# A change to a kernel

A Trainium2 kernel in raw Bass. Each change is traced through the code before it is run; then its result is given, and at the end why.

## The inputs

From the reference program:

~~~python
D_MODEL = 1024
BATCH = 1
SEQ = 512
DEPTH = 2
DEC_BATCH = 8
DEC_SEQ = 16
PAST_LEN = 256
CHUNK = 64
N_A = DEPTH // 2
N_B = DEPTH - N_A
HEAD_A = 64
H_A = D_MODEL // HEAD_A
LORA_DECAY = 64
LORA_AAA = 64
LORA_GATE = 128
HEAD_B = 64
H_B = D_MODEL // HEAD_B
D_B = H_B * HEAD_B
D_FF = -(-8 * D_MODEL // (3 * 256)) * 256
QBLK = 128
RMS_EPS = 1e-5
GN_EPS = 64e-5
SCALE = HEAD_B ** -0.5
F32 = jnp.float32
kernel_name = 'rwkv7_fox_yoco_stream_step'
_drawn_inputs = setup_inputs
def setup_inputs(seed: int = 0) -> dict:
    key = jax.random.key(seed)
    ks = iter(jax.random.split(key, 48))
    nrm = lambda shape, scale: scale * jax.random.normal(next(ks), shape, jnp.float32)
    uni = lambda shape, lo, hi: jax.random.uniform(next(ks), shape, jnp.float32, lo, hi)
    D = D_MODEL
    return {
        'x_prompt': nrm((BATCH, SEQ, D), 1.0),
        'x_sample': nrm((DEC_BATCH, DEC_SEQ, D), 1.0),
        'state_shift': nrm((N_A, DEC_BATCH, D), 1.0),
        'state_wkv': nrm((N_A, DEC_BATCH, H_A, HEAD_A, HEAD_A), 0.5),
        'cache_k': nrm((DEC_BATCH, PAST_LEN, H_B, HEAD_B), 1.0),
        'cache_v': nrm((DEC_BATCH, PAST_LEN, H_B, HEAD_B), 1.0),
        'cache_logf': jax.nn.log_sigmoid(uni((DEC_BATCH, PAST_LEN, H_B), 1.0, 4.0)),
        'ln1_g': 1.0 + nrm((DEPTH, D), 0.02),
        'ln2_g': 1.0 + nrm((DEPTH, D), 0.02),
        'w_gate': nrm((DEPTH, D, D_FF), D ** -0.5),
        'w_up': nrm((DEPTH, D, D_FF), D ** -0.5),
        'w_down': nrm((DEPTH, D_FF, D), D_FF ** -0.5),
        'mu': uni((N_A, 6, D), 0.0, 1.0),
        'w_r': nrm((N_A, D, D), D ** -0.5),
        'w_k': nrm((N_A, D, D), D ** -0.5),
        'w_v': nrm((N_A, D, D), D ** -0.5),
        'w_o': nrm((N_A, D, D), D ** -0.5),
        'w0': uni((N_A, D), -5.0, 1.0),
        'w1': nrm((N_A, D, LORA_DECAY), D ** -0.5),
        'w2': nrm((N_A, LORA_DECAY, D), 0.1 * LORA_DECAY ** -0.5),
        'a0': nrm((N_A, D), 0.5),
        'a1': nrm((N_A, D, LORA_AAA), D ** -0.5),
        'a2': nrm((N_A, LORA_AAA, D), 0.1 * LORA_AAA ** -0.5),
        'g1': nrm((N_A, D, LORA_GATE), D ** -0.5),
        'g2': nrm((N_A, LORA_GATE, D), LORA_GATE ** -0.5),
        'k_k': 0.85 + nrm((N_A, D), 0.02),
        'k_a': 1.0 + nrm((N_A, D), 0.02),
        'r_k': nrm((N_A, H_A, HEAD_A), 0.1),
        'lnx_g': 1.0 + nrm((N_A, D), 0.02),
        'lnx_b': nrm((N_A, D), 0.02),
        'kv_g': 1.0 + nrm((D,), 0.02),
        'w_kvf': nrm((D, 2 * D_B + H_B), D ** -0.5),
        'b_f': uni((H_B,), 1.0, 4.0),
        'w_q': nrm((N_B, D, D_B), D ** -0.5),
        'w_ob': nrm((N_B, D_B, D), D_B ** -0.5),
        'final_g': 1.0 + nrm((D,), 0.02),
    }
def setup_inputs(seed=0):
    import zlib
    import numpy as np
    out = dict(_drawn_inputs(seed))
    spreads = {}
    factors = {'ln2_g': 2.987,
     'w1': 8.0,
     'w2': 8.0,
     'k_k': 8.794,
     'k_a': 2.703,
     'lnx_g': 4.817,
     'lnx_b': 4.442,
     'kv_g': 2.771,
     'final_g': 8.655,
     'cache_k': 3.299,
     'cache_v': 2.954,
     'cache_logf': 8.0}
    for name, (base, spread) in spreads.items():
        noise = np.random.default_rng([zlib.crc32(name.encode()), seed]).standard_normal(out[name].shape)
        drawn = base * np.exp(spread * noise) if base else spread * noise
        out[name] = __import__('jax').numpy.asarray(drawn.astype(out[name].dtype))
    for name, factor in factors.items():
        out[name] = (out[name] * factor).astype(out[name].dtype)
    return out
~~~

## The kernel

This version passes the check below. Parts that the changes do not touch are left out, as marked.

~~~python
import numpy as np
D = 1024
P = 128
NF = D // P
TP = 512
NS = 8
TS = 16
T = TP + NS * TS
HALF = T // 2
NT = T // P
NPT = TP // P
HD = 64
# ... lines 13 to 33 left out
def tables():
# ... lines 35 to 38 left out
    row, col = np.arange(P)[:, None], np.arange(P)[None, :]
# ... lines 40 to 84 left out
def build(nc, src, dst):
# ... lines 86 to 88 left out
    MUL, ADD, SUB, MAX = ALU.mult, ALU.add, ALU.subtract, ALU.max
# ... lines 90 to 167 left out
    bk = rec("bk", [2, T])
    s_v = Space(rec.at, 229344)("s_v", [T])
# ... lines 170 to 182 left out
    ra = rec("ra", [2, 2, T])
# ... lines 184 to 236 left out
    def col(name, k):
        n = VECTORS.index(name)
        return vec[:, n, k:k + 1]
    ident = tab("ident")
    def pair_of(bank, rows=P, n=HALF):
# ... lines 242 to 245 left out
    def S(name):
        if name not in semaphores:
            semaphores[name] = nc.alloc_semaphore(name)
        return semaphores[name]
# ... lines 250 to 252 left out
    def take(key, bank, width=1):
        waits = sorted({owner[b] for b in range(bank, bank + width) if owner[b] is not None})
        place[key] = (bank, uses[bank], waits)
        uses[bank] += 1
        for b in range(bank, bank + width):
            owner[b] = (bank, uses[bank])
    def claim(pe, key):
        for bank, n in place[key][2]:
# ... lines 261 to 264 left out
    def filled(eng, key):
        bank, n, _ = place[key]
        eng.wait_ge(bank_filled[bank], n + 1)
        return bank
    def read(ins, key):
        ins.then_inc(bank_read[place[key][0]], 1)
    def emptied(eng, key):
        bank, n, _ = place[key]
        eng.wait_ge(bank_read[bank], n + 1)
    def emptied_at(*key):
        bank, n, _ = place[key]
        return bank_read[bank], n + 1
    def filled_at(*key):
        bank, n, _ = place[key]
# ... lines 279 to 283 left out
    C_R, C_L, C_K, C_V, C_O = (first_of[w] for w in ("w_r", "w_lora", "w_k", "w_v", "w_o"))
# ... lines 285 to 287 left out
    def lin_plan(c, n=4):
        flipped = C_KV <= c < C_F
        for q in range(n):
            take(("lin", c, q), (c + flipped) % 2 * 4 + q)
    RING_SLOT, RING_BEFORE, RING_LOADS = {}, {}, {}
    newest, loads = [None, None], [0, 0]
    for c in range(len(stream)):
        if c != C_L:
            at = (c + (C_K <= c < C_O)) % 2
# ... lines 297 to 310 left out
    def rms_plan(j, c):
        take(("rms", j), 2 if c % 2 and c != C_KV else 6, 2)
    def ffn_plan(l):
        for part, tiles in enumerate(FFT):
# ... lines 315 to 318 left out
            for mc in range(D // CW):
                for q in range(4):
                    take(("down", l, part, mc, q), (mc % 2) * 4 + q)
    take(("rms", 0), 6, 2)
    for c in range(C_R, C_L):
        if c - C_R >= 2:
            take(("low", c - C_R - 2), c % 2 * 4 + 2, 2)
        lin_plan(c)
    take(("low", 2), 2, 2)
    for c in range(C_K, C_V):
        lin_plan(c)
    for c in range(C_V, C_O):
        lin_plan(c, 3)
        if c == C_V:
            take(("zw", 0), 2, 2)
            take(("za", 0), 6, 2)
        if c == C_V + 1:
            take(("ss", 0), 6, 2)
# ... lines 337 to 342 left out
            STEPS[3 * (n + 1) + j].append((step, n))
    for k, step, hh in ((4, "s_from", 0), (6, "s_pre", 0), (7, "s_u", 0), (9, "s_out", 0), (11, "s_state", 0)):
        STEPS[k].append((step, hh))
    def tile_of(f):
        return 0 <= f < NF
# ... lines 348 to 354 stand in the diff
    for u in range(NT):
        gram_plan(0, u)
    for i in range(NF + 1):
        for k in range(SLOTS if i < NF else LAST_SLOTS):
            if tile_of(i):
                phase, n = PHASES[k]
                for part in PARTS:
                    if phase == "add":
                        for hh in range(2):
                            take(("add", i, part, hh, n), 2 * part + hh)
                    else:
                        take((phase, i, part, n), 2 * part + (phase == "off"))
            if tile_of(i + 1) and k == 0:
                take(("zw", i + 1), 4, 2)
                take(("za", i + 1), 6, 2)
            if tile_of(i) and k == 1:
                take(("bk_tok", i, 0), 4)
                take(("bk_tok", i, 1), 5)
            if tile_of(i + 1) and k == 1:
                take(("ss", i + 1), 6, 2)
            if tile_of(i) and k == 2:
                take(("bk_tok", i, 2), 5)
            if tile_of(i - 1):
                for step, n in STEPS[k]:
                    if step == "out":
                        take(("y", i - 1, n), 5)
                        take(("state", i - 1, n), 6)
                    elif step in ("pre", "u"):
                        take((step, i - 1, n), 4)
                    elif step == "s_state":
                        for g, bank in enumerate((4, 7)):
                            take(("s_state", i - 1, g), bank)
                    else:
                        take((step, i - 1), 5 if step == "s_out" else 7)
            if tile_of(i) and k == 10:
                take(("bonus", i), 7)
            if tile_of(i + 1) and FIRST_GRAM <= k < FIRST_GRAM + NT:
                gram_plan(i + 1, k - FIRST_GRAM)
            if i < NF and tile_of(i - 2) and k in OUTPUT_AT:
# ... lines 394 to 402 stand in the diff
        take(("lin", C_O + 1, q), 4 + q)
    for c in range(C_O + 2, C_O + 4):
        for q in range(4):
            take(("lin", c, q), (c + 1) % 2 * 4 + q)
# ... lines 407 to 413 left out
    take(("f",), 6, 2)
# ... lines 415 to 442 left out
        bank = place[first][0]
# ... lines 444 to 451 left out
    for j in range(NTURNS + 5):
        for i in turn(j):
            if score_col(i):
                take_beside(("score", i), ("score", i - 1))
            else:
                take(("score", i), j % 2 * 2 + (UNITS[i][2] if is_sample(i) else 0), 1 if is_sample(i) else 2)
        for i in turn(j - 3):
            if is_sample(i) and UNITS[i][2]:
                take_beside(out_key(i), out_key(i - 1))
            elif out_key(i) not in place:
                take(out_key(i), 7 if is_sample(i) else 6)
        for i in turn(j - 2):
            take(("prob", i), *prob_banks(i))
        for i in o_t_of(j - 4):
            if UNITS[i][2]:
                take_beside(("o_t", i), ("o_t", i - 1))
            else:
                take(("o_t", i), 7)
# ... lines 470 to 472 left out
    take(("rms", 4), 6, 2)
# ... lines 474 to 492 left out
    def load_chunk(sp, c):
# ... lines 494 to 497 left out
        sp.dma_start(raw[:, slot, 0:n], src[w][i]).then_inc(S(f"raw{slot}_in"), 16)
    def load_lora(sp):
        w, i, _ = stream[C_L]
        sp.wait_ge(S("normed"), NF)
        sp.dma_start(lora_raw[:, :, :].rearrange("p k n -> p (k n)"), src[w][i]).then_inc(S("lora_in"), 16)
    chunk_end = {C_L: filled_at("low", 2)}
    for c in list(range(C_R, C_L)) + list(range(C_K, C_V)) + list(range(C_O, C_O + 4)) + list(range(C_KV, C_KV + 4)) \
            + list(range(C_Q, C_Q + 4)) + list(range(C_OB, C_OB + 4)):
        chunk_end[c] = filled_at("lin", c, 3)
    for c in list(range(C_V, C_O)) + list(range(C_KV + 4, C_KV + 8)):
# ... lines 508 to 517 left out
    user_end = {"w": filled_at("low", 0), "a": filled_at("low", 1), "g": filled_at("low", 2),
                "r": chunk_end[C_L - 1], "k": chunk_end[C_V - 1], "v": chunk_end[C_O - 1], "o": chunk_end[C_O + 3],
# ... lines 520 to 555 left out
    LAST_CHUNKS = {"r": C_L - 1, "k": C_V - 1, "o": C_O + 3, "ffn0_raw": C_GU[0][0] + 1, "kv_raw": C_KV + 1, "q": C_OB - 1,
# ... lines 557 to 590 left out
    def pe_part(pe, c, user, ks, qs):
        hi, lo = chunk_views(c)
        xh, xl = x_of(user)
        for k in ks:
            if k == 0:
                pe.wait_ge(S("w_lo_made"), made(c))
                for q in qs:
                    claim(pe, ("lin", c, q))
            wait_split(pe, user, k)
            for q in qs:
                mt, t0 = q // 2, q % 2 * HALF
                mm = three(pe, ps[:, place[("lin", c, q)][0], 0:HALF], hi[:, k, mt * P:(mt + 1) * P],
                           lo[:, k, mt * P:(mt + 1) * P], xh[:, k, t0:t0 + HALF], xl[:, k, t0:t0 + HALF], k == 0, k == NF - 1)
                if k == NF - 1:
                    fill(mm, ("lin", c, q))
# ... lines 606 to 641 left out
        bank = claim(pe, key)
# ... lines 643 to 653 left out
        before = [u for u in USERS[:use[user]] if x_of(u)[0] is x_of(user)[0]]
# ... lines 655 to 705 left out
        bank = claim(pe, ("rms", j))
# ... lines 707 to 710 left out
    def dve_square_sum(dve, j, k0, k1, sq, tmp):
        for k in range(max(1, k0), k1):
# ... lines 713 to 715 left out
            dve.tensor_tensor(tmp[:, :], sq[:, 0, :] if k == 1 else tmp[:, :], sq[:, k % 2, :], ADD).then_inc(S("summed"), 1)
    def dve_rms(dve, j, chain, inv, tmp, tmp2):
        bank = filled(dve, ("rms", j))
# ... lines 719 to 831 left out
                        read(dve.tensor_tensor(gate_t[:, q, :], ps[:, bank, 0:HALF], rms_inv[:, t0:t0 + HALF], MUL), ("lin", cg, q))
# ... lines 833 to 850 left out
                        read(dve.tensor_tensor(hid, ps[:, bank, 0:HALF], e, MUL), ("lin", cg + 1, q))
# ... lines 852 to 856 left out
                        read(dve.scalar_tensor_tensor(e, e, 1.0, ps[:, place[("lin", cg, q)][0], 0:HALF], ADD, MUL), ("lin", cg, q))
# ... lines 858 to 861 left out
                        read(dve.tensor_tensor(gate_h[:, q % 2, :], ps[:, bank, 0:HALF], e, MUL), ("lin", cg + 1, q))
# ... lines 863 to 890 left out
        bank = filled(dve, key)
# ... lines 892 to 970 left out
        bank = filled(act, key)
# ... lines 972 to 984 left out
    def dve_first(dve, chain):
# ... lines 986 to 988 left out
        dve.tensor_scalar(one_minus_mu[:, :, :], vec[:, mu0:mu0 + 6, :], -1.0, 1.0, MUL, ADD).then_inc(S("one_minus_mu_made"), 1)
# ... lines 990 to 992 left out
        for k in range(NF + 2):
            if k < NF:
                dve.scalar_tensor_tensor(xn[:, k, :, 1:], by_streams(h[:, k, :]), col("ln1_0", k), by_streams(rms_inv0[:, :]), MUL, MUL)
                dve.scalar_tensor_tensor(xn[:, k, 1:NG - NS, 0], h[:, k, TS - 1:TP - 1:TS], col("ln1_0", k),
# ... lines 997 to 1016 left out
        dve.tensor_scalar(low_g[:, :], low_g[:, :], 0.5, 0.5, MUL, ADD).then_inc(S("low_g_made"), 1)
        dve.wait_ge(S("tables_in"), 16 * 2)
        chain(dve.tensor_scalar(half_w0a0[:, :, :], vec[:, VECTORS.index("w0"):VECTORS.index("w0") + 2, :], 0.5, None, MUL))
        chain(dve.tensor_scalar(one_minus_ka[:, :], vec[:, VECTORS.index("k_a"), :], -1.0, 1.0, MUL, ADD))
# ... lines 1021 to 1037 left out
    def dve_mix(dve, mi, k):
        e = NF * mi + k
        dve.wait_ge(S("kept"), e + 1)
        dve.scalar_tensor_tensor(by_streams(mix_at(e)), xn[:, k, :, 0:TS], col(f"mu{MIXES[mi][1]}", k), by_streams(mix_at(e)),
                                 MUL, ADD).then_inc(S("mixed"), 1)
# ... lines 1043 to 1059 left out
    def pe_first(pe):
# ... lines 1061 to 1069 left out
        for c in range(C_V, C_O):
# ... lines 1071 to 1080 left out
    def flat_pair(bank, n=T):
        return ps[:, bank:bank + 2, :].rearrange("p b n -> p (b n)")[:, 0:n]
    def rec_free(eng):
        eng.wait_ge(*chunk_end[C_O - 1])
        for q in range(3):
            emptied(eng, ("lin", C_O - 1, q))
# ... lines 1087 to 1110 left out
            if tile_of(i + 1) and FIRST_GRAM <= k < FIRST_GRAM + NT:
                pe_grams(pe, i + 1, k - FIRST_GRAM)
            if tile_of(i - 2) and k in OUTPUT_AT:
                pe_output(pe, i - 2, OUTPUT_AT[k])
    def pe_last_round(pe):
# ... lines 1116 to 1134 stand in the diff
            pe.matmul(ps[:, bank, 0:2 * P], ident, table[:, 0:2 * P], start=True, stop=True)
    def pe_logits(pe, f):
        pe.wait_ge(S("low_wa2_in"), 16 * (f + 1))
        if f == 0:
# ... lines 1139 to 1149 left out
        bank = claim(pe, ("ss", f))
# ... lines 1151 to 1153 left out
    def pe_grams(pe, f, u):
# ... lines 1155 to 1163 left out
        for hh, bank in enumerate(banks):
            rows = slice(hh * HD, (hh + 1) * HD)
            pe.matmul(ps[:, bank, 0:P], ra[rows, f % 2, A_OF, at], bk[rows, 0, at], start=True, stop=True)
        for hh, bank in enumerate(banks):
            rows = slice(hh * HD, (hh + 1) * HD)
            pe.matmul(ps[:, bank, P:2 * P], bk[rows, 0, at], ra[rows, f % 2, R_OF, at], start=True, stop=True)
        for hh, bank in enumerate(banks):
            rows = slice(hh * HD, (hh + 1) * HD)
            mm = pe.matmul(ps[:, bank, 2 * P:4 * P].rearrange("p (a t) -> p a t", a=2), bk[rows, 1, at],
                           ra[rows, f % 2, :, at], start=True, stop=True)
            fill(mm, ("gram", f, hh, u))
    def pe_key_tokens(pe, f, k):
        for j in ((0, 1) if k == 1 else (2,)):
            bank = claim(pe, ("bk_tok", f, j))
            for n in range(2 * j, min(2 * j + 2, NT)):
                for q in range(2):
                    at = (n % 2 * 2 + q) * P
                    mm = pe.transpose(ps[:, bank, at:at + P], bk[:, q, n * P:(n + 1) * P], ident)
# ... lines 1182 to 1184 left out
        bank = claim(pe, ("bonus", f))
# ... lines 1186 to 1241 left out
    def pe_states(pe, f, k):
# ... lines 1243 to 1251 left out
        for step, n in STEPS[k]:
            ts = slice(n * P, (n + 1) * P)
            if step == "pre":
# ... lines 1255 to 1257 left out
                pe.matmul(ps[:, bank, 0:P], ra[:, b, A_OF, ts], state_p[:, :, :], start=True, stop=False)
# ... lines 1259 to 1267 left out
            elif step == "out":
                in_y, in_state = claim(pe, ("y", f, n)), claim(pe, ("state", f, n))
                pe.matmul(ps[:, in_y, 0:P], ra[:, b, R_OF, ts], state_p[:, :, :], start=True, stop=False)
# ... lines 1271 to 1279 left out
            elif step == "s_from":
                bank = claim(pe, ("s_from", f))
                for s in range(NS):
                    for hh in range(2):
                        rows = slice(hh * HD, (hh + 1) * HD)
                        mm = pe.matmul(ps[rows, bank, s * 2 * TS:(s + 1) * 2 * TS].rearrange("p (q t) -> p q t", q=2), state_s[rows, s, :],
                                       ra[rows, b, :, TP + s * TS:TP + (s + 1) * TS], start=True, stop=True)
# ... lines 1287 to 1310 left out
            else:
# ... lines 1312 to 1314 left out
                for q in range(2):
                    for g, bank in enumerate(banks):
                        rows = slice(g * HD, (g + 1) * HD)
                        for hh in range(2):
                            out = ps[hh * HD:(hh + 1) * HD, bank, 0:HALF_STATES].rearrange("p (s i) -> p s i", s=NS // 2)
                            mm = pe.matmul(out, bk_tok[rows, b, SAMPLE, q, hh * HD:(hh + 1) * HD], spread[rows, q, hh, :, :],
                                           start=q == 0, stop=q == 1)
# ... lines 1322 to 1328 stand in the diff
            bank = claim(pe, ("y_t", f))
            for t in range(NT):
                mm = pe.transpose(flat_pair(bank)[:, t * P:(t + 1) * P], k_t[:, f, t * P:(t + 1) * P], ident)
            fill(mm, ("y_t", f))
        elif step == "sv_t":
            pe.wait_ge(S("sv_made"), f + 1)
            bank = claim(pe, ("sv_t", f))
            for t in range(NT):
                mm = pe.transpose(flat_pair(bank)[:, t * P:(t + 1) * P], bonus_v(f)[:, t * P:(t + 1) * P], ident)
            fill(mm, ("sv_t", f))
        else:
            pe.wait_ge(S("low_g2_in"), 16 * (f + 1))
            bank = claim(pe, ("zg", f))
            for b in range(2):
                mm = pe.matmul(ps[:, bank + b, 0:HALF], low_g2[:, f % 3, :], low_g[:, b * HALF:(b + 1) * HALF], start=True, stop=True)
            fill(mm, ("zg", f))
    def act_rec(act, i, chain):
        for k in range(SLOTS):
# ... lines 1347 to 1358 left out
            if tile_of(i - 1):
                act_states(act, i - 1, k)
# ... lines 1361 to 1364 left out
            if i == NF - 1 and k >= SLOTS - 5:
                act_x_hi(act, "o", k - (SLOTS - 5), r_t[:, k - (SLOTS - 5), :], emptied_at("zg", k - (SLOTS - 5)))
            if i == NF - 1 and k == SLOTS - 3:
                filled(act, ("s_state", NF - 2, 1))
                make_hi(act, C_O)
# ... lines 1370 to 1376 left out
    def act_last_round(act, chain):
        f, done = NF - 1, NF - 2
        act_x_hi(act, "o", NF - 3, r_t[:, NF - 3, :], emptied_at("zg", NF - 3))
        for k in range(1, LAST_SLOTS):
            if k == LAST_SLOTS - 1:
                make_hi(act, C_O + 1)
# ... lines 1383 to 1394 stand in the diff
        act_square(act, f)
        act_roots(act, NF, f, chain)
        act_x_hi(act, "o", f, r_t[:, f, :], (S("last_output_made"), 1))
    def act_key_tokens(act, f, k):
# ... lines 1399 to 1404 left out
        bank = filled(act, ("bonus", f))
# ... lines 1406 to 1408 left out
    def act_scaled(act, f):
        act.wait_ge(S("var_made"), f + 1)
        bank = filled(act, ("y_t", f))
        read(act.activation(r_t[:, f, :], flat_pair(bank), ACT.Identity, scale=col("lnx_g", f), bias=col("lnx_b", f)), ("y_t", f))
# ... lines 1413 to 1419 left out
    def act_roots(act, f, done, chain):
        if tile_of(f):
            act.preload_act_table_set("natural_log_exp_and_others")
        if done is not None and tile_of(done):
            act.wait_ge(S("var_made"), done + 1)
# ... lines 1425 to 1429 left out
        if done is not None and tile_of(done):
# ... lines 1431 to 1466 left out
    def act_states(act, f, k):
        for step, n in STEPS[k]:
            if step == "u":
                bank = filled(act, ("u", f, n))
                if n:
                    filled(act, ("y", f, n - 1))
                read(act.activation(u_tok[:, :, :], ps[:, bank, 0:P].rearrange("p (h i) -> p h i", h=2), ACT.Copy), ("u", f, n))
            elif step == "out":
                bank = filled(act, ("y", f, n))
                read(act.activation(k_t[:, f, n * P:(n + 1) * P], ps[:, bank, 0:P], ACT.Copy), ("y", f, n))
            elif step == "s_from":
                bank = filled(act, ("s_from", f))
                if f:
                    filled(act, ("s_out", f - 1))
                read(act.activation(s_from[:, :, :].rearrange("p q (s t) -> p q s t", s=NS),
                                    ps[:, bank, 0:2 * NS * TS].rearrange("p (s q t) -> p q s t", s=NS, q=2), ACT.Copy), ("s_from", f))
            elif step == "s_u":
                bank = filled(act, ("s_u", f))
                if f:
                    act.wait_ge(S("spread_made"), f)
                read(act.activation(su_tok[:, :, :], ps[:, bank, 0:P].rearrange("p (h i) -> p h i", h=2), ACT.Copy), ("s_u", f))
            elif step == "s_out":
                bank = filled(act, ("s_out", f))
                read(act.activation(k_t[:, f, TP:T], ps[:, bank, 0:P], ACT.Copy), ("s_out", f))
# ... lines 1491 to 1498 left out
    def pool_rec(pool, i, chain):
        for k in range(SLOTS):
# ... lines 1501 to 1506 left out
            if tile_of(i - 1) and k == 6:
# ... lines 1508 to 1510 left out
                if f >= 2:
                    filled(pool, ("sv_t", f - 2))
# ... lines 1513 to 1536 left out
    def pool_prepare(pool, f, k, chain):
# ... lines 1538 to 1540 left out
        elif k == 7:
# ... lines 1542 to 1545 left out
            chain(pool.tensor_scalar(gate_a[:, :], gate_a[:, :], col("k_a", f), one_minus_ka[:, f:f + 1], MUL, ADD))
            pool.tensor_tensor(k_t[:, f, :], k_t[:, f, :], gate_a[:, :], MUL).then_inc(S("k_made"), 1)
        elif k == 9:
# ... lines 1549 to 1552 left out
            pool.tensor_tensor(bk[:, 1, :], k_t[:, f, :], e_neg[:, :], MUL).then_inc(S("k_decayed"), 1)
        elif k in (12, 15):
# ... lines 1555 to 1557 left out
            pool.tensor_tensor(ra[:, f % 2, R_OF, at], r_t[:, f, at], c_mid[:, at], MUL).then_inc(S("r_made"), 1)
    def dve_rec(dve, i, chain):
        for k in range(SLOTS):
# ... lines 1561 to 1568 left out
            if tile_of(i - 2):
                if k == 0:
                    dve_sums(dve, i - 2, chain)
                elif k == 1:
                    dve_centre(dve, i - 2, chain)
                elif k == 3:
                    dve_variance(dve, i - 2)
            if tile_of(i - 1):
                dve_states(dve, i - 1, k, chain)
            if tile_of(i - 2) and k == 8:
                dve_normed(dve, i - 2)
            if tile_of(i - 2) and k == 12:
                dve_bonus(dve, i - 2)
# ... lines 1582 to 1584 left out
                dve_grams(dve, i + 1, k - FIRST_GRAM)
            if tile_of(i - 2) and k in (17, 19):
                dve_output(dve, i - 2, (k - 17) // 2)
    def dve_last_round(dve, chain):
        f, done = NF - 1, NF - 2
# ... lines 1590 to 1621 stand in the diff
        dve_sums(dve, f, chain)
        dve_centre(dve, f, chain)
        dve_variance(dve, f)
        dve_normed(dve, f)
        bank = filled(dve, ("y_t", f))
        emptied(dve, ("sv_t", f))
        read(dve.scalar_tensor_tensor(r_t[:, f, :], flat_pair(bank), col("lnx_g", f), ra[:, 0, 0, :], MUL, MUL), ("y_t", f))
        emptied(dve, ("y_t", f))
        dve.tensor_tensor(r_t[:, f, :], r_t[:, f, :], ra[:, 0, 1, :], ADD).then_inc(S("last_output_made"), 1)
        small(f)
    def dve_variance(dve, f):
        dve.wait_ge(S("y_squared"), f + 1)
        dve.tensor_reduce(stats[:, 1, :], r_t[:, f, :].rearrange("p (g i) -> p g i", i=HD), AX.X, ADD).then_inc(S("var_made"), 1)
    def dve_normed(dve, f):
        groups = k_t[:, f, :].rearrange("p (g i) -> p g i", i=HD)
        dve.wait_ge(S("std_made"), f + 1)
        dve.tensor_tensor(groups, groups, stats[:, 1, :].unsqueeze(2).broadcast_to([P, 2 * NT, HD]), MUL).then_inc(S("y_normed"), 1)
    def dve_keys(dve, f):
        if f:
            dve.wait_ge(S("a_made"), f)
        dve.tensor_scalar(kk[:, :], k_t[:, f, :], col("k_k", f), None, MUL).then_inc(S("kk_made"), 1)
# ... lines 1643 to 1645 left out
        bank = filled(dve, ("ss", f))
        read(dve.tensor_scalar(halves(tmp_q[:, :]), pair_of(bank), 1e-24, None, MAX), ("ss", f))
    def dve_halve(dve, f, chain):
        emptied(dve, ("zw", f))
        chain.mark(dve.tensor_scalar(sig_w[:, :], sig_w[:, :], 0.5, 0.5, MUL, ADD))
        emptied(dve, ("za", f))
        dve.tensor_scalar(gate_a[:, :], gate_a[:, :], 0.5, 0.5, MUL, ADD).then_inc(S("gate_a_made"), 1)
# ... lines 1653 to 1664 left out
    def dve_prepare(dve, f, k, chain):
        if k == 5:
# ... lines 1667 to 1669 left out
            chain.mark(dve.tensor_tensor_scan(c_sum[:, :], tab("keep"), sig_w[:, :], 0.0, MUL, ADD))
# ... lines 1671 to 1676 left out
        elif k == 7:
            d = decays[:, f % 3, :]
            chain.wait()
            dve.tensor_tensor(d[:, 0:NPT - 1], c_mid[:, P - 1:TP - P:P], c_sum[:, P + HD - 1:TP:P], ADD)
# ... lines 1681 to 1683 left out
        elif k == 10:
# ... lines 1685 to 1688 left out
            dve.tensor_tensor(bk[:, 0, :], tmp_q[:, :], e_neg[:, :], MUL).then_inc(S("b_made"), 1)
        elif k == 13:
# ... lines 1691 to 1693 left out
            dve.scalar_tensor_tensor(ra[:, f % 2, A_OF, :], kk[:, :], -1.0, c_sum[:, :], MUL, MUL).then_inc(S("a_made"), 1)
    def dve_merge(dve, f, k):
        phase, n = PHASES[k]
        m = LEVELS[n]
        for part in PARTS:
# ... lines 1699 to 1707 left out
            else:
                if n == 1:
                    dve.wait_ge(S("inv_seeded"), f + 1)
                for hh in range(2):
# ... lines 1712 to 1719 left out
                    read(dve.tensor_tensor(z, before, ps[:, bank, 0:(u1 - u0) * 64].rearrange("p (u b c) -> p u b c", u=u1 - u0, c=m),
                                           ADD), key)
    def dve_states(dve, f, k, chain):
        for step, n in STEPS[k]:
            if step == "pre":
                bank = filled(dve, ("pre", f, n))
                if n:
                    filled(dve, ("u", f, n - 1))
                read(dve.tensor_copy(u_pre[:, :, :], ps[:, bank, 0:P].rearrange("p (h i) -> p h i", h=2)), ("pre", f, n))
                if n == 0:
                    dve.wait_ge(S("state_zeroed"), f + 1)
                else:
                    emptied(dve, ("state", f, n - 1))
                chain.mark(dve.tensor_scalar(state_d[:, :, :], state_p[:, :, :], decays[:, f % 3, n:n + 1], None, MUL))
            elif step == "out":
                bank = filled(dve, ("state", f, n))
                chain.wait()
                filled(dve, ("y", f, n))
                for hh in range(2):
                    rows = slice(hh * HD, (hh + 1) * HD)
                    ins = dve.scalar_tensor_tensor(state_p[rows, hh, :], ps[rows, bank, rows], decays[rows, f % 3, n:n + 1],
                                                   state_d[rows, hh, :], MUL, ADD)
                read(ins, ("state", f, n))
            elif step == "s_pre":
                bank = filled(dve, ("s_pre", f))
                read(dve.tensor_copy(su_pre[:, :, :], ps[:, bank, 0:P].rearrange("p (h i) -> p h i", h=2)), ("s_pre", f))
            elif step == "s_state":
                for g in range(2):
                    bank = filled(dve, ("s_state", f, g))
                    half = state_s[:, g * NS // 2:(g + 1) * NS // 2, :]
                    read(dve.tensor_tensor(half, half, ps[:, bank, 0:HALF_STATES].rearrange("p (s i) -> p s i", s=NS // 2), ADD),
                         ("s_state", f, g))
        if k == 8:
            emptied(dve, ("s_u", f))
            if f:
                filled(dve, ("s_state", f - 1, 1))
            if f >= 2:
                filled(dve, ("sv_t", f - 2))
            dve.tensor_tensor(spread[:, 0, :, :, :], su_tok[:, :, :].unsqueeze(2).broadcast_to([P, 2, NS // 2, HD]),
                              stream_of_row(), MUL).then_inc(S("spread_made"), 1)
    def dve_sums(dve, f, chain):
# ... lines 1761 to 1763 left out
        chain.mark(dve.tensor_reduce(stats[:, 0, :], k_t[:, f, :].rearrange("p (g i) -> p g i", i=HD), AX.X, ADD))
    def dve_centre(dve, f, chain):
        groups = k_t[:, f, :].rearrange("p (g i) -> p g i", i=HD)
        chain.wait()
        dve.scalar_tensor_tensor(groups, stats[:, 0, :].unsqueeze(2).broadcast_to([P, 2 * NT, HD]), -1.0 / HD, groups, MUL, ADD) \
           .then_inc(S("y_centred"), 1)
    def dve_bonus(dve, f):
# ... lines 1771 to 1780 stand in the diff
    def dve_output(dve, f, step):
        out_f = r_t[:, f, :]
        if step == 0:
            emptied(dve, ("y_t", f))
            bank = filled(dve, ("sv_t", f))
            read(dve.tensor_tensor(out_f, out_f, flat_pair(bank), ADD), ("sv_t", f))
        elif step == 1:
            emptied(dve, ("sv_t", f))
            bank = filled(dve, ("zg", f))
            read(dve.tensor_tensor(halves(out_f), halves(out_f), pair_of(bank), MUL), ("zg", f))
    def pe_fox(pe):
# ... lines 1792 to 1799 left out
        for j in range(NTURNS + 5):
# ... lines 1801 to 1811 left out
            if j == NTURNS + 1:
                pe_part(pe, C_OB, "ob", range(2), range(4))
        pe_part(pe, C_OB, "ob", range(2, NF), range(4))
    def pe_scores(pe, i):
        kind, a, n = UNITS[i]
        bank = claim(pe, ("score", i))
# ... lines 1818 to 1834 left out
        bank = claim(pe, key)
# ... lines 1836 to 1844 left out
        bank = claim(pe, key) if kind == "s" or n == NPT - 1 else place[key][0]
# ... lines 1846 to 1940 left out
    def dve_fox(dve, chain):
# ... lines 1942 to 1956 left out
        bank = filled(dve, ("f",))
# ... lines 1958 to 1964 left out
        dve.tensor_scalar(log_u[:, :], log_e[:, :], 1.0, None, ADD).then_inc(S("f_u_made"), 1)
        dve.wait_ge(S("f_ln_made"), 1)
        chain(dve.tensor_scalar(log_u[:, :], log_u[:, :], -1.0, None, ADD))
        chain(dve.tensor_scalar(log_m[:, :], log_u[:, :], 0.0, None, ALU.is_equal))
        chain(dve.tensor_tensor(log_u[:, :], log_u[:, :], log_m[:, :], ADD))
# ... lines 1970 to 1974 left out
        chain(dve.tensor_tensor(log_l[:, :], log_l[:, :], log_m[:, :], ADD))
# ... lines 1976 to 1980 left out
        dve.tensor_tensor_scan(c_new[:, 0:TP], one(TP), logf[:, 0:TP], 0.0, MUL, ADD)
        dve.tensor_tensor_scan(c_new[:, TP:T], tab("keep", 2 * NH)[:, TP:T], logf[:, TP:T], 0.0, MUL, ADD).then_inc(S("decay_made"), 1)
# ... lines 1983 to 1987 left out
        for j in range(NTURNS + 1):
            for i in turn(j):
# ... lines 1990 to 1999 left out
                for hh in range(1 if kind == "s" else 2):
                    decay = past_decay[:, n, :] if kind == "s" else key_decay[:, a % 2, hh, 0:keys]
                    ins = dve.tensor_tensor_reduce(probs[i % 4][:, hh, 0:keys], ps[:, bank + hh, at:at + keys], decay, 1.0, 3e38, ADD, ALU.min,
# ... lines 2003 to 2021 left out
    def pool_fox(pool, chain):
# ... lines 2023 to 2032 left out
        for i in range(NU):
            kind, a, n = UNITS[i]
            if kind == "s":
# ... lines 2036 to 2044 left out
                ins = pool.tensor_tensor(past_decay[:, n, PAST:], new_rows[:, n, :], s_mask[:, a, :], ADD)
            else:
# ... lines 2047 to 2051 left out
                ins = pool.tensor_tensor(last, last, tab("causal").unsqueeze(1).broadcast_to([P, 2, P]), ADD)
# ... lines 2053 to 2061 left out
    with block:
        @block.sync
        def _(sp):
            early = TABLE["ones"][1]
            sp.dma_start(table[:, 0:early], src["table"][:, 0:early]).then_inc(S("ones_in"), 16)
            for n in range(NF // 2):
                sp.dma_start(h[:, 2 * n:2 * n + 2, :], src["x"][:, 2 * n:2 * n + 2, :]).then_inc(S(f"x{n}_in"), 16)
            sp.dma_start(vec[:, :, :], src["vec"]).then_inc(S("vectors_in"), 16)
            sp.dma_start(shift_tab[:, :, :], src["shift"]).then_inc(S("shift_tab_in"), 16)
            load_chunk(sp, 0)
            sp.dma_start(b_f[0:2 * NH, :], src["b_f"]).then_inc(S("tables_in"), 16)
            sp.dma_start(table[:, early:], src["table"][:, early:MERGE_AT]).then_inc(S("tables_in"), 16)
# ... lines 2074 to 2079 left out
            for c in range(C_K, C_O):
                load_chunk(sp, c)
            mixes_used(sp)
            for f in range(2):
                if f:
                    sp.wait_ge(S("low_wa2_in"), 16 * f)
                sp.dma_start(low_wa2[:, f, :], src["low_wa2"][f]).then_inc(S("low_wa2_in"), 16)
            sp.dma_start(state_s[:, :, :], src["state"][0]).then_inc(S("state_s_in"), 16)
            sp.wait_ge(*chunk_end[C_O - 1])
            sp.dma_start(merge_tab[:, :], src["table"][:, MERGE_AT:]).then_inc(S("merge_tab_in"), 16)
            for f in range(NF):
                if f + 2 < NF:
                    filled(sp, ("za", f))
                    sp.wait_ge(S("low_wa2_in"), 16 * (f + 2))
                    sp.dma_start(low_wa2[:, f % 2, :], src["low_wa2"][f + 2]).then_inc(S("low_wa2_in"), 16)
                if f == NF - 1:
                    filled(sp, ("u", f - 1, NPT - 1))
                    load_chunk(sp, C_O)
# ... lines 2098 to 2100 left out
                if f:
# ... lines 2102 to 2104 left out
                    sp.dma_start(state_s[:, :, :], src["state"][f]).then_inc(S("state_s_in"), 16)
                if f >= 3:
                    filled(sp, ("zg", f - 3))
                if f:
                    sp.wait_ge(S("low_g2_in"), 16 * f)
                sp.dma_start(low_g2[:, f % 3, :], src["low_g2"][f]).then_inc(S("low_g2_in"), 16)
            for part in PARTS:
                for hh in range(2):
                    emptied(sp, ("add", NF - 1, part, hh, len(LEVELS) - 1))
            filled(sp, ("bk_tok", NF - 1, 2))
            sp.dma_start(h[:, :, :], src["x"]).then_inc(S("x_again_in"), 16)
            filled(sp, ("s_out", NF - 1))
            load_chunk(sp, C_O + 1)
            emptied(sp, ("state", NF - 1, NPT - 1))
            store_state_p(sp, NF - 1)
            sp.wait_ge(S("state_s_made"), NF)
            sp.dma_start(dst["state_s"][NF - 1], state_s[:, :, :]).then_inc(S("state_s_stored"), 16)
            sp.wait_ge(S("state_p_stored"), 32 * NF)
            sp.wait_ge(S("state_s_stored"), 16 * NF)
            for c in range(C_O + 2, C_OB):
                load_chunk(sp, c)
                if c == C_Q:
                    for n in (C_KV + 1, C_KV + 3):
                        for q in range(4):
                            emptied(sp, ("lin", n, q))
                    sp.dma_start(dst["k"], key_t[:, :, :]).then_inc(S("kv_stored"), 16)
                if c == C_Q + 1:
                    for q in range(3):
                        emptied(sp, ("lin", C_F - 1, q))
# ... lines 2134 to 2138 left out
            sp.dma_start(s_mask[:, :, :], src["s_mask"]).then_inc(S("s_mask_in"), 16)
# ... lines 2140 to 2143 left out
            def load_past(s):
                if s >= 2:
                    filled(sp, ("score", unit["s", s - 2, 1]))
                sp.dma_start(past_k[:, s % 2, :, :], src["past_k"][s]).then_inc(S(f"past_k{s % 2}_in"), 16)
# ... lines 2148 to 2151 left out
                sp.dma_start(past_log[:, s % 2, :, :], src["past_logf"][s]).then_inc(S(f"past_log{s % 2}_in"), 16)
# ... lines 2153 to 2157 left out
                sp.dma_start(past_v[:, s % 2, :, :], src["past_v"][s]).then_inc(S(f"past_v{s % 2}_in"), 16)
# ... lines 2159 to 2187 left out
        def _(act):
# ... lines 2189 to 2196 left out
            for c in range(C_O + 2, C_O + 5):
# ... lines 2198 to 2208 left out
        def _(pe):
# ... lines 2210 to 2215 left out
            for c in range(C_O + 2, C_O + 4):
# ... lines 2217 to 2224 left out
        def _(dve):
            chain = Chain(dve, "dve_step")
            dve_first(dve, chain)
            rec_free(dve)
            for u in range(NT):
                dve_grams(dve, 0, u)
            for i in range(NF):
                dve_rec(dve, i, chain)
            dve_last_round(dve, chain)
            dve.wait_ge(S("x_again_in"), 16)
            for c in range(C_O, C_O + 4):
                if c > C_O:
                    make_lo(dve, c + 1)
                if c == C_O + 3:
                    dve_raw(dve, "ffn0_raw", 1, "ln2_0", 0, NF - 2)
                for q in range(4):
                    add_to_h(dve, ("lin", c, q), None, 2 * (c - C_O) + q // 2, q % 2 * HALF)
# ... lines 2242 to 2254 left out
            for k in range(NF):
                dve.scalar_tensor_tensor(h[:, k, :], h[:, k, :], col("final_g", k), rms_inv[:, :], MUL, MUL) \
# ... lines 2257 to 2261 left out
def pack_inputs(i):
# ... lines 2263 to 2275 left out
    flat = {"ln1_0": a["ln1_g"][0], "ln1_1": a["ln1_g"][1], "ln2_0": a["ln2_g"][0], "ln2_1": a["ln2_g"][1],
            "w0": a["w0"][0], "a0": a["a0"][0], "k_k": a["k_k"][0], "k_a": a["k_a"][0], "r_k": a["r_k"][0].reshape(D),
            "kv_g": a["kv_g"], "final_g": a["final_g"], "lnx_g": a["lnx_g"][0], "lnx_b": a["lnx_b"][0]}
# ... lines 2279 to 2313 left out
def kernel(**inputs):
# ... lines 2315 to 2319 left out
    arrays, src, dst = {}, {}, {}
    for name, a in packed.items():
        arrays[f"in_{name}"] = a
        src[name] = nc.dram_tensor(f"in_{name}", a.shape, mybir.dt.from_np(a.dtype), kind="ExternalInput").ap()
    for name, shape in OUTPUTS.items():
        dst[name] = nc.dram_tensor(f"out_{name}", shape, mybir.dt.float32, kind="ExternalOutput").ap()
    build(nc, src, dst)
    r = run_bass_kernel_spmd(nc, [arrays], core_ids=[0])
    return unpack_outputs({n: r.results[0][f"out_{n}"] for n in OUTPUTS})
~~~

## The check

Each version is built for the chip and then run in the instruction-level simulator with its race detector on. The run must end, and the outputs must be finite and agree with the reference within bounds. A version can fail by a data race, a semaphore race, a deadlock, NaN or inf, wrong values, a read of memory that it has not written, or a refusal by the build. The simulator fills memory that was never written with NaN and refuses most reads of bytes that still belong to an earlier tile.

## Change 1, to the kernel above

~~~diff
--- before.py
+++ after.py
@@ -348,7 +348,7 @@
     FIRST_GRAM = SLOTS - NT - 1
     LAST_SLOTS = 15
     OUTPUT_AT = {15: "y_t", 17: "sv_t", 18: "zg"}
-    LAST_OUTPUT_AT = {1: ("zg", NF - 1), 7: ("y_t", NF - 2), 8: ("sv_t", NF - 2), 9: ("zg", NF - 2), 10: ("sv_t", NF - 1)}
+    LAST_OUTPUT_AT = {1: ("zg", NF - 1), 8: ("y_t", NF - 2), 9: ("sv_t", NF - 2), 10: ("zg", NF - 2), 11: ("sv_t", NF - 1)}
     def gram_plan(f, u):
         for hh in range(2):
             take(("gram", f, hh, u), (4, 5 if u or f == 0 else 7)[hh])
@@ -394,9 +394,9 @@
                 take((OUTPUT_AT[k], i - 2), 6, 2)
             if i == NF and k in LAST_OUTPUT_AT:
                 take(LAST_OUTPUT_AT[k], 0, 2)
-            if i == NF and k in (3, 11):
+            if i == NF and k in (5, 12):
                 for q in range(2):
-                    take(("lin", C_O, q if k == 3 else 2 + q), 2 + q if k == 3 else q)
+                    take(("lin", C_O, q if k == 5 else 2 + q), 2 + q if k == 5 else q)
     for q in range(4):
         if q == 2:
             take(("y_t", NF - 1), 6, 2)
@@ -1116,19 +1116,21 @@
         f = NF - 1
         for k in range(LAST_SLOTS):
             pe_states(pe, f, k)
-            if 3 <= k < 9:
-                pe_part(pe, C_O, "o", (k - 3,), (0, 1))
+            if 5 <= k < 11:
+                pe_part(pe, C_O, "o", (k - 5,), (0, 1))
             if k in LAST_OUTPUT_AT:
                 step, of = LAST_OUTPUT_AT[k]
                 pe_output(pe, of, step)
-            if k >= 11:
-                pe_part(pe, C_O, "o", (k - 11,), (2, 3))
-        pe_part(pe, C_O, "o", (4, 5), (2, 3))
+            if k >= 12:
+                pe_part(pe, C_O, "o", (k - 12,), (2, 3))
+        pe_part(pe, C_O, "o", range(3, NF - 2), (2, 3))
         pe_part(pe, C_O, "o", (NF - 2,), range(4))
-        pe_part(pe, C_O + 1, "o", range(NF - 1), (0, 1))
+        pe_part(pe, C_O + 1, "o", range(5), (0, 1))
         pe_output(pe, f, "y_t")
-        pe_part(pe, C_O + 1, "o", range(NF - 1), (2, 3))
+        pe_part(pe, C_O + 1, "o", range(5, NF - 1), (0, 1))
+        pe_part(pe, C_O + 1, "o", range(4), (2, 3))
         pe_part(pe, C_O, "o", (NF - 1,), range(4))
+        pe_part(pe, C_O + 1, "o", range(4, NF - 1), (2, 3))
         pe_part(pe, C_O + 1, "o", (NF - 1,), range(4))
     def pe_filler(pe, bank, times=1):
         for _ in range(times):
@@ -1322,7 +1324,7 @@
                         if q:
                             fill(mm, ("s_state", f, g))
     def bonus_v(f):
-        return s_v[:, :] if f < NF - 2 else bk[:, 1, :]
+        return s_v[:, :] if f < NF - 2 else bk[:, f - (NF - 2), :]
     def pe_output(pe, f, step):
         if step == "y_t":
             pe.wait_ge(S("y_normed"), f + 1)
@@ -1383,12 +1385,11 @@
             if k == 1:
                 bank = filled(act, ("zg", f))
                 read(act.activation(halves(ra[:, 0, 0, :]), pair_of(bank), ACT.Copy), ("zg", f))
-            elif k == 2:
+            act_states(act, f, k)
+            if k == 5:
                 act_square(act, done)
-            act_states(act, f, k)
-            if k == 4:
                 act_roots(act, NF, done, chain)
-            elif k == 7:
+            elif k == 8:
                 act_scaled(act, done)
             elif k == 11:
                 act_x_hi(act, "o", done, r_t[:, done, :], emptied_at("zg", done))
@@ -1590,32 +1591,31 @@
         def small(k):
             dve_x_lo(dve, "o", k, r_t[:, k, :])
         for k in range(LAST_SLOTS):
-            if k == 0:
+            if k == 11:
+                emptied(dve, ("zg", f))
+                bank = filled(dve, ("sv_t", f))
+                read(dve.scalar_tensor_tensor(ra[:, 0, 1, :], flat_pair(bank), col("lnx_b", f), ra[:, 0, 0, :], ADD, MUL), ("sv_t", f))
+            dve_states(dve, f, k, chain)
+            if k == 3:
                 make_lo(dve, C_O)
                 dve_sums(dve, done, chain)
                 small(0)
+            elif k == 5:
+                dve_centre(dve, done, chain)
                 small(1)
-            elif k == 1:
-                dve_centre(dve, done, chain)
-            elif k == 2:
+                dve_variance(dve, done)
                 small(2)
+            elif k == 6:
+                dve_normed(dve, done)
+                small(3)
                 dve_bonus(dve, done)
-            elif k == 3:
-                dve_variance(dve, done)
-            dve_states(dve, f, k, chain)
-            if k in (3, 4):
-                small(k)
-            elif k == 5:
-                dve_normed(dve, done)
+            elif k == 7:
+                small(4)
+                dve_bonus(dve, f)
+            elif k == 8:
                 small(NF - 3)
-            elif k in (8, 9):
-                dve_output(dve, done, k - 8)
-                if k == 9:
-                    dve_bonus(dve, f)
-            elif k == 11:
-                emptied(dve, ("zg", f))
-                bank = filled(dve, ("sv_t", f))
-                read(dve.scalar_tensor_tensor(ra[:, 0, 1, :], flat_pair(bank), col("lnx_b", f), ra[:, 0, 0, :], ADD, MUL), ("sv_t", f))
+            elif k in (9, 10):
+                dve_output(dve, done, k - 9)
             elif k == 12:
                 small(done)
         make_lo(dve, C_O + 1)
@@ -1771,10 +1771,8 @@
         emptied(dve, ("bonus", f))
         if f < NF - 2:
             filled(dve, ("s_state", f + 1, 1))
-        elif f == NF - 2:
+        else:
             filled(dve, ("bk_tok", NF - 1, 2))
-        else:
-            filled(dve, ("sv_t", f - 1))
         dve.tensor_tensor(bonus_v(f).rearrange("p (t h i) -> p t h i", t=NT, h=2),
                           v_tok[:, :, f * P:(f + 1) * P].rearrange("p t (h i) -> p t h i", h=2),
                           bonus[:, f % 3, :, :].unsqueeze(3).broadcast_to([P, NT, 2, HD]), MUL).then_inc(S("sv_made"), 1)
~~~

### Trace

1. Hunks in diff order.
 - Plan table: y_t(6), sv_t(6), zg(6), sv_t(7) move from k = 7, 8, 9, 10 to 8, 9, 10, 11. All are pairs on PSUM banks 0-1.
 - Plan: lin(C_O) q0, q1 (banks 2, 3) move from k = 3 to 5. q2, q3 (banks 0, 1) move from k = 11 to 12.
 - PE last round: C_O parts run at k = 5..10 and 12..14, with a re-cut tail around y_t(7).
 - `bonus_v`: f = 6 moves from bk[:,1,:] to bk[:,0,:]. f = 7 stays on bk[:,1,:].
 - ACT last round: square and roots of tile 6 move to k = 5 after the states, and the scaled step to k = 8.
 - DVE last round: make_lo, sums, centre, small(k), variance, normed, bonus and outputs are re-slotted. The sv_t(7) read now precedes dve_states(11).
 - `dve_bonus`: f = 7 waits on bk_tok(7,2) instead of sv_t(6).

2. Does the plan order match PE's claim order on banks 0-1? The plan gives zg(7) k=1, y_t(6) k=8, sv_t(6) k=9, zg(6) k=10, sv_t(7) k=11, lin q2/q3 k=12. PE runs `if k in LAST_OUTPUT_AT` from the same table, and `if k >= 12` claims q2, q3 with ks 0 at k = 12. Banks 2-3 are claimed at k = 5 by both. The orders agree.

3. Are all contraction slices accumulated once? C_O q0, q1: k = 5..10 gives ks 0..5, then (6), then (7). C_O q2, q3: k = 12, 13, 14 gives 0, 1, 2; range(3,6) gives 3, 4, 5; then 6 and 7. C_O+1 q0, q1: 0..4, 5..6, 7. C_O+1 q2, q3: 0..3, 4..6, 7. Each has k == 0 first and NF-1 last. Open groups sit in separate banks, so no `start` clears another group's written bits, per the Trainium skill's PSUM page.

4. Banks 4..7 at the tail: the plan takes lin(C_O+1) q0, q1 on 4, 5, then y_t(7) on 6-7, then q2, q3 on 6, 7. PE claims q0/q1 first, `pe_output(pe, f, "y_t")` second, q2/q3 third. The q2 claim waits for DVE's y_t(7) read. That read depends on normed and on sv_t(7), not on any later PE work, so it closes.

5. Does PE's wait for the x splits close a cycle with DVE? PE k=5 needs make_lo(C_O) and small(0), both at DVE k=3, after "pre" n=0 from PE k=3. PE k=6 needs small(1), DVE k=5. PE k=7 needs small(2), DVE k=5 behind `dve_variance`, which waits y_squared from ACT k=5. ACT k=5 first does `act_states` (y(7,0), from PE k=5) and then waits y_centred, issued by DVE earlier in its k=5. PE k=8 needs small(3), DVE k=6 behind std_made from ACT k=5. PE k=9 needs small(4), DVE k=7. PE k=10 needs small(5), DVE k=8. Each dependence points backward in k or, inside k=5, follows the order just given. small() runs 0, 1, ..., 7 in order, so its counter keeps its meaning.

6. Tile 6's chain: y_normed(7 counts) at DVE k=6 feeds PE y_t(6) at k=8, ACT scaled at k=8, PE sv_t(6) at k=9, DVE output 0 at k=9, PE zg(6) at k=10, DVE output 1 at k=10, and act_x_hi(6) at ACT k=11. sv_made reaches 7 at DVE k=6 and 8 at DVE k=7, ahead of PE's waits at k=9 and k=11. No cycle.

7. DVE k=11 now waits sv_t(7) before `dve_states`. Does PE k=11 need anything from DVE's states(11)? With `STEPS[3 * (n + 1) + j]`, k=11 holds "out" n=2 plus s_state. state(7,2) on bank 6 needs state(7,1), read at DVE k=8. y on bank 5 follows s_out, read by ACT k=9. s_state on banks 4 and 7 follows u(7,2) and s_out banks that ACT reads by k=10. spread q=0 is DVE k=8; the q=1 producer is left out. sv_t(7) itself waits only for sv_made 8 and zg(6)'s read at DVE k=10. Nothing printed reaches DVE states(11).

8. Chain marks: at k=3 "pre" marks state_d and then dve_sums marks stats. At k=5 "out" does `chain.wait()` and dve_centre does so again. Both producers are on DVE, and the later mark is the one waited for. The skill's VectorE page warns that same-engine read-after-write needs a wait. Here a wait stands before the reads of state_d and stats[:,0,:]. The Chain class is left out, so the two pending marks rest on its wait covering the latest one.

9. bonus_v on bk. Who else touches bk? Pool writes bk[:,1,:] (k_decayed) and DVE writes bk[:,0,:] (b_made) only in prepare for tiles up to 7, in earlier rounds. Grams(7) run in round i = 6. The last printed PE readers are the bk_tok(7,·) transposes, over both `bk[:, q, ...]`. `filled(dve, ("bk_tok", NF - 1, 2))` stands in front of both bonus writes, and per the skill's TensorE page matmuls complete in program order, so j = 0, 1 are done too.

10. Dropping `filled(dve, ("sv_t", f - 1))` for f = 7: at DVE k=7 sv_t(6) has not been read yet (PE k=9). Had both shared bk[:,1,:] this would overwrite live data. Tile 6 now lives in bk[:,0,:], T columns away, so the wait is not needed.

11. Is bk[:,0,:] free of another tenant during the last round? SP executes `filled(sp, ("bk_tok", NF - 1, 2))` and then `sp.dma_start(h[:, :, :], src["x"])`. That wait suggests h may lie over something the bk transposes read. If h covered bk[:,0,:], the x reload and the bonus write would race, since both wait only for bk_tok. The earlier version used bk[:,1,:] for both tiles, so it shows nothing about half 0. The printed layout puts `s_v` at `rec.at` immediately after bk, so bk lies just under s_v. The address of h is left out, as are the C_O+1 views. This stays open and no printed line shows an overlap.

12. ra[:,0,1,:] at DVE k=11: ra[:,0] belonged to tile 6, whose states ended in round i = 7. ra[:,0,0,:] is read after `emptied(dve, ("zg", f))`. The later STT reading ra[:,0,1,:] sits behind many DVE instructions and several waits, with y_t(7) between. Closed.

13. Weighing: deadlock is excluded on the printed lines by steps 5 to 7, and arithmetic by step 3. The riskiest new access is bonus(6) into bk[:,0,:]. Against the known readers it is closed by `filled(dve, ("bk_tok", NF - 1, 2))`; a hidden overlay with h would make it a data race. The forecast is a pass, with that race as the main alternative.

Verdict before the run: it passes the check (chance of passing: 70 in 100).

### Result

The version failed with a data race.

~~~text
RaceCondition: Single-core race (core 0)
WRITE(bk_98) without proper synchronization with prior op WRITE(h_65) that updates x_again_in to 16, but this WRITE only waited on x_again_in >= 0. The prior op is SDMA packets on HWDGE queue of SP (qSPDynamicHW) engines 0,1,2,3,4,5,6,7,8,9,10,11,12,13,14,15 (#70 on engine 0).
Prior Instruction I-287 :  SP DMACopy wait:S[bank5_filled]>=85 out=[dt.float32@h_65_set:[[5120, 128], [1, 5120]]] in=[dt.float32@in_x_set:[[5120, 128], [1, 5120]]] queue=qSPDynamicHW mode=Copy oob_is_err=True cce_op=AluOpType.bypass single_packet=False ant_dge_precooked=True  update:S[x_again_in]+=16
Current Instruction I-22705 : DVE TensorTensor wait:S[bank5_filled]>=85 out=[dt.float32@bk_98_set:[[1280, 128], [1, 640]]] in=[dt.float32@v_tok_62_set+768:[[5120, 128], [1024, 5], [1, 128]], dt.float32@bonus_102_set:[[30, 128], [1, 10], [0, 64]]] op=AluOpType.mult  update:S[sv_made]++1
~~~

## Trying a fix

Step 11 left exactly this open: I-22705 is `dve_bonus` for tile 6 (`v_tok` offset 768), writing `bk[:,0,:]`; I-287 is the `h` reload. Both wait only for `bank5_filled` 85. `bonus_v` set it off; tile 6 must return to half 1, with tile 7 after `sv_t(6)`.

~~~diff
--- before.py
+++ after.py
@@ -1325,5 +1325,5 @@
                             fill(mm, ("s_state", f, g))
     def bonus_v(f):
-        return s_v[:, :] if f < NF - 2 else bk[:, f - (NF - 2), :]
+        return s_v[:, :] if f < NF - 2 else bk[:, 1, :]
     def pe_output(pe, f, step):
         if step == "y_t":
@@ -1612,9 +1612,10 @@
             elif k == 7:
                 small(4)
-                dve_bonus(dve, f)
             elif k == 8:
                 small(NF - 3)
             elif k in (9, 10):
                 dve_output(dve, done, k - 9)
+                if k == 9:
+                    dve_bonus(dve, f)
             elif k == 12:
                 small(done)
@@ -1772,6 +1773,8 @@
         if f < NF - 2:
             filled(dve, ("s_state", f + 1, 1))
+        elif f == NF - 2:
+            filled(dve, ("bk_tok", NF - 1, 2))
         else:
-            filled(dve, ("bk_tok", NF - 1, 2))
+            filled(dve, ("sv_t", f - 1))
         dve.tensor_tensor(bonus_v(f).rearrange("p (t h i) -> p t h i", t=NT, h=2),
                           v_tok[:, :, f * P:(f + 1) * P].rearrange("p t (h i) -> p t h i", h=2),
~~~

Half 1 held both bonus tiles beside the same reload in the passing kernel, so the reported overlap goes. Tile 7 now overwrites tile 6 only after PE's `sv_t(6)`, which DVE awaits at k = 9 anyway. PE first needs `sv_made` 8 at k = 11, so no cycle arises. The remaining risk is a fault in another re-slotted step over a left-out overlay, hidden by the first message. Chance of passing: 84 in 100.

The patched version passed the check.

The run confirms that the reported race is gone and no other shows; a chip run was not made. It is a cure: half 1 lies clear of the reload, as the passing runs show; the address of `h` is left out. It gives up separate halves and bonus(7) at k = 7; the rest of the re-slotting stays. "Both wait only" is false, here and in step 11: SP also waits on the `add` banks, DVE on `bonus`. "must return to half 1" is too strong: SP could await `sv_t(6)` before reloading.

## Why change 1 failed

The message reports two overlapping writes with no wait between them. The rule is that one of them must be ordered after the other has completed, for instance by a wait on its semaphore or through a chain of waits. A wait that both writers share orders neither, and DVE waits on `x_again_in` only after the last round. In the passing kernel tile 6 used `bk[:, 1, :]`, clear of the reload.

A chip can be harmed too. The Trainium skill's DMA page makes the completion semaphore the ordering an author has. A bonus written after the load destroys reloaded `x`; a load landing between bonus and transpose destroys the bonus.

The trace in hindsight. Step 11 reached the right pair, then left it open on this ground: "The earlier version used bk[:,1,:] for both tiles, so it shows nothing about half 0." That inference is wrong. The SP wait for `("bk_tok", NF - 1, 2)` before the reload points to `h` overlapping `bk`, which those transposes read. The earlier `dve_bonus(6)` wrote `bk[:, 1, :]` behind that same wait, unordered against the reload, and passed. So `h` does not reach half 1, and the overlap had to be suspected in half 0, the half the change picks. The patched version, back on half 1 for both tiles, passed as well.

Step 9 was incomplete. It answered "Who else touches bk?" from Pool, DVE and PE, leaving out the DMA that waits for the same `bk_tok` fill, which only step 11 took up. Step 13 then kept the open race as the main alternative to a pass, and named that fill as closing the new access against the known readers, although the fill releases both writers. Step 7 slipped on a bank: `s_out` is on bank 5, and the tenant of bank 7 before `s_state` is `s_u`, which ACT reads at k = 7; its conclusion stands. Step 12 slipped on an instruction: the later `scalar_tensor_tensor` reads `ra[:, 0, 0, :]`, and `ra[:, 0, 1, :]` is read by the `tensor_tensor` after `emptied(dve, ("y_t", f))`; its conclusion stands too.

To carry over. When a change moves a buffer into another half of reused SBUF, look for DMAs elsewhere that wait for the old contents' last reader, since they likely refill that space. A wait that releases both the refill and the new write orders neither against the other.
